# A change to a kernel

A Trainium2 kernel in Tile. Each change is traced through the code before it is run; then its result is given, and at the end why.

## The inputs

From the reference program:

~~~python
D_MODEL = 1024
BATCH = 1
SEQ = 2048
DEPTH = 1
D_INNER = D_MODEL
HEAD_DIM = 64
N_HEADS = D_INNER // HEAD_DIM
N_MIXERS = 2
GRID_W = 64
NA_ROWS = 8
NA_COLS = 16
NA_QBLOCK = 16
NA_KBLOCK = NA_QBLOCK + NA_COLS
DIL_PAIRS = ((128, 1), (512, 4), (2048, 16))
N_DIL_GROUPS = len(DIL_PAIRS)
RMS_EPS = 1e-6
NEG_INF = -1e30
kernel_name = "hybrid_natten_dilated_encoder"
_drawn_inputs = setup_inputs
def setup_inputs(seed: int = 0) -> dict:
    key = jax.random.key(seed)
    ks = jax.random.split(key, 10)
    f32 = jnp.float32
    n_in_a = 4 * D_INNER
    n_in_b = (3 * N_DIL_GROUPS + 1) * D_INNER
    return {
        "x": jax.random.normal(ks[0], (BATCH, SEQ, D_MODEL), f32),
        "norm_0": 1.0 + 0.02 * jax.random.normal(ks[1], (D_MODEL,), f32),
        "w_in_0": jax.random.normal(ks[2], (D_MODEL, n_in_a), f32) * D_MODEL ** -0.5,
        "rpb_0": 0.02 * jax.random.normal(ks[3], (N_HEADS, 2 * NA_ROWS - 1, 2 * NA_COLS - 1), f32),
        "w_out_0": jax.random.normal(ks[4], (D_INNER, D_MODEL), f32) * D_INNER ** -0.5,
        "norm_1": 1.0 + 0.02 * jax.random.normal(ks[5], (D_MODEL,), f32),
        "w_in_1": jax.random.normal(ks[6], (D_MODEL, n_in_b), f32) * D_MODEL ** -0.5,
        "w_out_1": jax.random.normal(ks[7], (D_INNER, D_MODEL), f32) * D_INNER ** -0.5,
        "norm_f": 1.0 + 0.02 * jax.random.normal(ks[8], (D_MODEL,), f32),
    }
def setup_inputs(seed=0):
    import zlib
    import numpy as np
    out = dict(_drawn_inputs(seed))
    spreads = {}
    factors = {'norm_0': 8.0, 'rpb_0': 24.106, 'norm_f': 8.985}
    for name, (base, spread) in spreads.items():
        noise = np.random.default_rng([zlib.crc32(name.encode()), seed]).standard_normal(out[name].shape)
        drawn = base * np.exp(spread * noise) if base else spread * noise
        out[name] = __import__('jax').numpy.asarray(drawn.astype(out[name].dtype))
    for name, factor in factors.items():
        out[name] = (out[name] * factor).astype(out[name].dtype)
    return out
~~~

## The kernel

This version passes the check below. Parts that the changes do not touch are left out, as marked.

~~~python
from contextlib import ExitStack
from types import SimpleNamespace
import numpy as np
import concourse.bass as bass
import concourse.tile as tile
from concourse import mybir
from concourse._compat import with_exitstack
from concourse.masks import make_identity
F32 = mybir.dt.float32
F32R = mybir.dt.float32r
BF16 = mybir.dt.bfloat16
I32 = mybir.dt.int32
AF = mybir.ActivationFunctionType
OP = mybir.AluOpType
PSUM = bass.MemoryType.PSUM
DRAM = bass.MemoryType.DRAM
S, D, H, HD = 2048, 1024, 16, 64
# ... lines 18 to 32 left out
FIRST = [0, 0, 1, 2, 3, 4, 5, 6]
# ... lines 34 to 36 left out
def bias_tables(rpb):
    out = []
    for t, (u0, u1) in enumerate(TYPE_ROWS):
        T = (0, 1, 3)[t]
        got = []
        for G in (1, 0):
            qr, col, strip, kr, c = np.ogrid[T * 8:T * 8 + 8, :8, :WIDE[G], T * 8 + u0:T * 8 + u1, :8]
            half = []
            for g in GROUPS[G]:
# ... lines 46 to 51 left out
                half.append(np.where(ok, b, np.float32(NEG)).reshape(NP, 2, 64, -1))
            got.append(np.concatenate(half, axis=2).transpose(0, 2, 1, 3).reshape(NP, 128, -1))
# ... lines 54 to 56 left out
    at, n = {}, 0
# ... lines 58 to 65 left out
def build(ctx, tc, x, xr, xt, wg, bias, w_out, n0, nf, out):
# ... lines 67 to 74 left out
    vsd = {f: dram.tile([4, 128, 512], F32, name=f"vsd{f}") for f in ("S1", "S4")}
    vsp = {f: dram.tile([4, 2, 128, 512], F32, name=f"vsp{f}") for f in ("S2", "S3")}
    vu1 = dram.tile([4, 128, 512], F32, name="vu1")
    wod = {f: dram.tile([128, 4, 2, 512], F32, name=f"wod{f}") for f in ("T1", "T2", "T3", "T4")}
# ... lines 79 to 89 left out
    def vh(shape, dt, nm):
# ... lines 91 to 93 left out
        return vhalf.pop(0)
# ... lines 95 to 98 left out
    mp = pool("mp", 10)
# ... lines 100 to 103 left out
    lp = pool("lp", 1)
    ev = pool("ev", 8)
# ... lines 106 to 110 left out
    z = ev([128, 512], BF16, "z")
    nc.vector.memset(z, 0.0)
    zp = bank(512, "zp")
    for _ in range(8):
# ... lines 115 to 125 left out
    def rsqrt(y, m, n):
# ... lines 127 to 129 left out
        nc.vector.tensor_scalar(y.bitcast(I32), h, -1, 0x5F3759DF, op0=OP.mult, op1=OP.add)
        for _ in range(3):
            nc.vector.tensor_tensor(a, y, y, OP.mult)
            nc.vector.scalar_tensor_tensor(a, a, -0.5, m, op0=OP.mult, op1=OP.mult)
            nc.vector.scalar_tensor_tensor(y, a, 1.5, y, op0=OP.add, op1=OP.mult)
    hh, hl = {}, {}
    rb = {}
# ... lines 137 to 140 left out
        kind, a, b = it
# ... lines 142 to 149 left out
    def use_item(it):
        kind, a, b = it
        state["event"] = clock[0]
        t = raws.pop(it)
# ... lines 154 to 183 left out
    def stats(c):
        ss = rows.pop(c)
        m = tiny.tile([128, 8], F32, name="m")[:, :4]
        nc.vector.tensor_tensor(m, ss[:, 0:8:2], ss[:, 1:8:2], OP.add)
        nc.vector.tensor_scalar(m, m, 1.0 / D, EPS, op0=OP.mult, op1=OP.add)
        rsqrt(rt[:, 4 * c:4 * c + 4], m, 4)
        if c < 2:
            nc.vector.tensor_scalar(rth[:, 4 * c:4 * c + 4], rt[:, 4 * c:4 * c + 4], 0.5, None, op0=OP.mult)
    dgs = {}
    def diagonal(c):
        dg = ev([128, 512], F32, "dg")
        for i in range(4):
            nc.vector.tensor_scalar(dg[:, i * 128:(i + 1) * 128], ident, rt[:, 4 * c + i:4 * c + i + 1], None,
                                    op0=OP.mult)
        dgs[c] = h, l = ev([128, 512], F32R, "dgh"), ev([128, 512], F32R, "dgl")
        nc.scalar.activation(h, dg, AF.Copy)
        nc.vector.tensor_tensor(l, dg, h.bitcast(F32), OP.subtract)
    def spread_rstd(c):
        p = bank(512, "prb")
        h, l = dgs.pop(c)
        nc.tensor.matmul(p, onesr, h, start=True, stop=False)
        nc.tensor.matmul(p, onesr, l, start=False, stop=True)
        rb[c] = rbp([128, 512], F32, "rb")
        if c < 2:
            nc.scalar.activation(lay("k", rb[c]), of("k", p), AF.Copy)
        else:
            nc.scalar.activation(rb[c], p, AF.Copy)
    def reorder_rstd(c):
        t = rbp([128, 512], F32, "rb")
        nc.scalar.activation(t.rearrange("p (s r c) -> p s r c", r=8, c=8),
                             rb[c].rearrange("p (r s c) -> p s r c", s=8, c=8), AF.Copy)
        rb[c] = t
# ... lines 216 to 221 left out
    for n, (k, j, ph, c) in enumerate(halves):
# ... lines 223 to 227 left out
    for n, (k, j, ph, c) in enumerate(halves):
# ... lines 229 to 241 left out
    def may_use(it):
        kind, a, b = it
        d = state["done_halves"]
        if kind == "w":
# ... lines 246 to 248 left out
            return sum(1 + (KINDS["v"] <= t[0] < KINDS["g"]) for t in live | {tiles_(a, b)}) <= 8
        if kind == "x":
            return sum(last_use["x", i] >= d for i in {i[2] for i in items[:state["used"]] if i[0] == "x"} - {b}) < 2
# ... lines 252 to 254 left out
    def load_ahead():
        while state["loaded"] < min(len(items), state["used"] + AHEAD):
# ... lines 257 to 259 left out
    def consume(n, asked=False, turn=False):
        for _ in range(n):
# ... lines 262 to 271 left out
    def need(it):
        while it in items[state["used"]:]:
# ... lines 274 to 281 left out
    def store(key, lag, f):
        n = len(later)
        while n and later[n - 1][0] > clock[0] + lag:
            n -= 1
        later.insert(n, (clock[0] + lag, key, f))
    def due(n):
        clock[0] += n
        while later and later[0][0] <= clock[0]:
            later.pop(0)[2]()
    written = set()
    def must(*keys):
        assert all(k in written for k in keys), keys
        for n in range(len(later) - 1, -1, -1):
            if later[n][1] in keys:
                for _ in range(n + 1):
                    later.pop(0)[2]()
                break
    def evac(kind, hp, c, p, then):
        tmp = ev([128, 512], F32, "tmp")
        nc.vector.tensor_tensor(lay(kind, tmp), of(kind, p), lay(kind, rb[c]), OP.mult)
        then.append(lambda: give(kind, hp, c, tmp))
    def give(kind, hp, c, t, bank_=False):
        while sum(e[1][0] in "kqg" for e in later) > 1:
            later.pop(0)[2]()
        s = slice(c * 512, c * 512 + 512)
        written.add((kind, hp, c))
        to, at = (lambda o: lay(kind, o), of(kind, t)) if bank_ else (lambda o: o, t)
        if kind == "g":
            sg = ev([128, 512], F32, "sg")
            nc.scalar.activation(to(sg), at, AF.Tanh, scale=0.5)
            nc.vector.scalar_tensor_tensor(to(sg), to(sg), 1.0, at, op0=OP.add, op1=OP.mult)
            store(("g", hp, c), 12, lambda: nc.sync.dma_start(sgd[hp][:, s], sg))
            return
        if bank_:
            t = ev([128, 512], F32, kind)
            nc.scalar.activation(to(t), at, AF.Copy, scale=HD ** -0.5 if kind == "q" else 1.0)
        elif kind == "q":
            nc.scalar.activation(t, t, AF.Copy, scale=HD ** -0.5)
        store((kind, hp, c), 12, lambda: nc.sync.dma_start((qd if kind == "q" else kd)[hp][:, s], t))
# ... lines 321 to 331 left out
            nc.tensor.matmul(p, wh[w, b][:, cols], hl[k, c], start=False, stop=False)
            yield 1
            nc.tensor.matmul(p, wl[w, b][:, cols], hh[k, c], start=False, stop=(k == NK - 1))
            if k % 4 == 3 and n == last_use["w", w]:
                freed.add((*w, b))
            yield 1
        return p
    def evac_v(u, t, p):
        v = ev([128, 512], F32, "v")
        nc.scalar.activation(v, p, AF.Copy, scale=rth[:, t:t + 1] if t < 8 else 0.5)
        dst = vd[u].rearrange("h n d -> n h d")[t * 128:t * 128 + 128]
        written.add(("v", u, t))
        store(("v", u, t), 8, lambda: nc.sync.dma_start(dst, v.rearrange("p (h d) -> p h d", h=4)))
    order7 = (1, 6, 2, 7, 5, 4, 3)
    uses = {1: ("A11", "B11"), 2: ("A12", "B21"), 3: ("S4", "B22"), 4: ("A22", "T4"),
            5: ("S1", "T1"), 6: ("S2", "T2"), 7: ("S3", "T3")}
    quarter = {"A11": 0, "A12": 1, "A21": 2, "A22": 3}
    def seven_products(us, c0, X1, also):
# ... lines 350 to 356 stand in the diff
            b = 512 * quarter[f]
            nc.sync.dma_start(A[n, f], wg[KINDS[k] + j, :, b:b + 512])
        def form(n, P):
            src = A[n, uses[P][0]]
            F[n, P] = t = wp([128, 2, 512], F32R, "f")
            nc.scalar.activation(t[:, 0], src, AF.Copy)
            nc.vector.tensor_tensor(t[:, 1], src, t[:, 0].bitcast(F32), OP.subtract)
        def sum_(n, f):
            a, b, o = {"S1": ("A21", "A22", OP.add), "S2": ("S1", "A11", OP.subtract),
                       "S3": ("A11", "A21", OP.subtract), "S4": ("A12", "S2", OP.subtract)}[f]
            A[n, f] = xp([128, 512], F32, "s") if f in ("S1", "S2") else A[n, {"S3": "A21", "S4": "A12"}[f]]
            nc.vector.tensor_tensor(A[n, f], A[n, a], A[n, b], o)
        def product(n, P):
            if P in (1, 6, 5):
                B[n, P] = bank(512, "pp")
                for Q in {1: (2,), 6: (7, 4), 5: (3,)}[P]:
                    B[n, Q] = B[n, P]
            x, t = X1[uses[P][1]], F.pop((n, P))
            for k in range(4):
                c = slice(k * 128, k * 128 + 128)
                for m in range(3):
                    nc.tensor.matmul(B[n, P], t[:, int(m == 2), c], x[k][int(m == 1)],
                                     start=P in (1, 6, 5) and k == 0 and m == 0, stop=k == 3 and m == 2,
                                     skip_group_check=True)
                    due(1)
        def keep(n, home=None):
            kind = us[n][0]
            U[n, 1] = home or ep([128, 512], F32, "p1")
            nc.scalar.activation(lay(kind, U[n, 1]), of(kind, B[n, 1]), AF.Copy)
        def add(n, i, P):
            kind = us[n][0]
            U[n, i] = xp([128, 512], F32, "u")
            nc.vector.tensor_tensor(lay(kind, U[n, i]), of(kind, B[n, P]), lay(kind, U[n, 1]), OP.add)
        def out_(n, a, c, P, u, then):
# ... lines 391 to 399 stand in the diff
                for f in ("A21", "A22", "A11"):
                    load_w(n + 2, f)
            if j == 0 and n + 1 <= last:
                load_w(n + 1, "A12")
            while made[0] < len(seq) and made[0] <= i + lead:
                form(*seq[made[0]])
                made[0] += 1
            f = {0: "S1", 1: "S2", 2: "S3", 4: "S4"}.get(j)
            if f and n + 1 <= last:
                sum_(n + 1, f)
        def after(n, P, then):
            kind, j = us[n]
            if P == 1:
                keep(n)
            elif P == 6:
                add(n, "2", 6)
            elif P == 2:
                if c0 == 0:
                    evac(kind, 2 * j, c0, B[n, 2], then)
                else:
                    then.append(lambda kind=kind, j=j, p=B[n, 2]: give(kind, 2 * j, c0, p, True))
            elif P == 7:
                add(n, "3", 7)
            elif P == 5:
                out_(n, 1, c0 + 1, 5, U[n, "3"], then)
            elif P == 4:
                out_(n, 1, c0, 4, U[n, 1], then)
            elif P == 3:
                out_(n, 0, c0 + 1, 3, U[n, "2"], then)
        def run():
            then = []
            for i, (n, P) in enumerate(seq):
                product(n, P)
                now, then = then, []
                after(n, P, then)
                for f in now:
                    f()
                ahead(i)
# ... lines 438 to 444 stand in the diff
        return g0[:, r:r + 1]
    def load_x(c0, f, k, to, cols=slice(0, 512)):
        r, c = int(f[1]) - 1, int(f[2]) - 1 + c0
        nc.sync.dma_start(to[:, cols], xt[(4 * r + k) * 128:(4 * r + k + 1) * 128, c * 512 + cols.start:c * 512 + cols.stop])
    def normed(f, c, k, t):
        nc.vector.scalar_tensor_tensor(t, t, gain(f, k), rb[c], op0=OP.mult, op1=OP.mult)
    def split_to(h, l, t, scale):
        if scale is None:
            nc.scalar.activation(h, t, AF.Copy)
            nc.vector.tensor_tensor(l, t, h.bitcast(F32), OP.subtract)
        else:
            nc.scalar.activation(h, t, AF.Copy, scale=scale)
            nc.vector.scalar_tensor_tensor(l, t, scale, h.bitcast(F32), op0=OP.mult, op1=OP.subtract)
    VR, W = {}, {}
    def load_v0(u, a, b, t=None, cols=slice(0, 512), by=nc.sync):
        key = u, a, b
        if key not in VR:
            VR[key] = t or raw([128, 512], F32, "raw")
        o = 512 * b
        by.dma_start(VR[key][:, cols], wg[KINDS["v"] + 2 * u + a, :, o + cols.start:o + cols.stop])
    def split_v(u, a, b, ks=(0, 1), by=None, fresh=True):
        t = VR[u, a, b].rearrange("p (k c) -> p k c", c=256)
        if ks[0] == 0 and (a == 0 if by is None else a == 1) and fresh:
# ... lines 468 to 470 left out
        if by is None:
# ... lines 472 to 484 left out
    w_of = {1: ((0, 0), (0, 1)), 2: ((0, 2), (0, 3)), 3: (("S4", 0), ("S4", 1)), 4: (("A22", 0), ("A22", 1)),
            5: (("S1", 0), ("S1", 1)), 6: (("S2", 0), ("S2", 1)), 7: (("S3", 0), ("S3", 1))}
    def load_s(q, *js):
        for j in js:
            if q in vsp:
# ... lines 490 to 492 left out
                for i, t in enumerate(W[q, b]):
# ... lines 494 to 496 left out
            nc.sync.dma_start(t, wg[KINDS["v"] + 2 + j % 2, :, 1024 + 512 * (j // 2):1536 + 512 * (j // 2)] if q == "A22" else vsd[q][j])
    def split_s(q, *js):
        for j in js:
# ... lines 500 to 503 left out
            split_to(h, l, VR.pop((q, j)).rearrange("p (k c) -> p k c", c=256), None)
    def part_of_values(p, X, P, i):
        o = slice(i * 128, i * 128 + 128)
        for k in range(4):
            x, w = X[uses[P][1]][k], [a[:, k % 2] for a in W[w_of[P][k // 2]]]
            for m, (a, b) in enumerate(((x[0], w[0]), (x[0], w[1]), (x[1], w[0]))):
# ... lines 510 to 512 left out
    def stage_one():
        us = [("k", j) for j in range(4)] + [(k, j) for j in range(4) for k in "qg"]
        X1 = {f: [(xs([128, 512], F32R, "h"), xs([128, 512], F32R, "l")) for _ in range(4)]
              for f in ("B11", "B21", "B22")}
        spot = mkp([128, 3, 512], F32, "spot")
        land = {f: [p([128, n], F32, "land")[:, :512] for _ in range(4)]
                for f, p, n in (("x22", xp, 512), ("x11", vh, 512))}
        land["x12"] = [rbp([128, 512], F32, "land") for _ in range(2)] + [kp([128, 960], F32, "land")[:, :512] for _ in range(2)]
        sixth = sixths()
        land["x21"] = [spot[:, k] for k in range(3)] + [lp([128, 512], F32, "land")]
        slots = {"T1": [(xs, 512)] * 8, "T2": [(mp, 512)] * 8, "T3": [(sp, 512)] * 2 + sixth,
                 "T4": [(mp, 512)] * 2 + [(qp, 512)] * 2 + [(vh, 512)] * 4}
        def load(f, *ks):
            for k in ks:
                load_x(0, f, k, land[f][k])
        def split(f, t, ks, scale=None):
            for k in ks:
                if f[0] == "T":
                    X1.setdefault(f, []).append(tuple(place_of(a) for a in slots[f][2 * k:2 * k + 2]))
                split_to(*X1[f][k], land[t][k], gain(scale, k) if isinstance(scale, str) else scale)
        rows_in = {}
        def load_rows(c, hs, p):
            for h in hs:
                t, j = 4 * c + h // 2, h % 2
                rows_in[t, j] = p([128, 512], F32, "row")
                nc.sync.dma_start(rows_in[t, j], xr[t * 128:t * 128 + 128, 512 * j:512 * j + 512])
        def square_rows(c, hs):
            for h in hs:
                t, j = 4 * c + h // 2, h % 2
                square(t, j, rows_in.pop((t, j)))
        VS = {}
        def value_rows(j):
            spot = mkp([128, 3, 512], F32, "vs")
            homes = [spot[:, k] for k in range(3)] + [kp([128, 960], F32, "vs")[:, :512]]
            a, b = j % 2, j // 2
            for f, u, h in (("A21", 1, 0), ("A22", 1, 2), ("A11", 0, 0), ("A12", 0, 2)):
                VS[f] = homes.pop()
                o = 512 * (b + h)
                nc.sync.dma_start(VS[f], wg[KINDS["v"] + 2 * u + a, :, o:o + 512])
        def value_sum(j, f):
            a, b, to, o = {"S1": ("A21", "A22", "A22", OP.add), "S3": ("A11", "A21", "A21", OP.subtract),
                           "S2": ("S1", "A11", "A11", OP.subtract), "S4": ("A12", "S2", "A12", OP.subtract)}[f]
# ... lines 555 to 558 left out
        def value_split(j, f):
            h, l = ev([128, 512], F32R, "vsh"), ev([128, 512], F32R, "vsl")
            split_to(h, l, VS[f], None)
            for i, s in enumerate((h, l)):
# ... lines 563 to 567 left out
        def square_more(m):
            for j, t in enumerate(more_rows.pop(m)):
                square(8 + m, j, t)
        E, C = 6, 42
# ... lines 572 to 575 left out
        seven = seven_products(us, 0, X1, None)[2]
        made = [0]
        def forms(to):
            while made[0] <= min(to, len(seq) - 1):
                seven.form(*seq[made[0]])
                made[0] += 1
        todo = {}
        def on(i, f, *a):
            todo.setdefault(i, []).append((f, a))
        then = []
        def step(i):
            n, P = seq[i]
            seven.product(n, P)
            now, then[:] = then[:], []
            if i >= 2 * E:
                seven.after(n, P, then)
            elif P == 1:
                seven.keep(n, kp([128, 960], F32, "p1")[:, :512] if n > 3 else accs[n - 2] if n > 1 else None)
            for f in now:
                f()
            for f, a in todo.pop(i, ()):
                f(*a)
        def first_values(k, ts=(0, 1, 2, 3)):
            x = X1["B%d1" % (k // 4 + 1)][k % 4]
            h, l = W[0, k // 2][0][:, k % 2], W[0, k // 2][1][:, k % 2]
            for m, (a, b) in enumerate(((x[0], h), (x[0], l), (x[1], h))):
# ... lines 602 to 607 left out
        def sums(*ks):
            for k in ks:
                a, b, c = land["x11"][k], land["x12"][k], land["x22"][k]
                nc.scalar.activation(b, b, AF.Copy, scale=gain("x12", k))
                nc.vector.scalar_tensor_tensor(c, c, gain("x22", k), b, op0=OP.mult, op1=OP.subtract)
                nc.vector.scalar_tensor_tensor(b, a, gain("x11", k), b, op0=OP.mult, op1=OP.subtract)
                nc.vector.scalar_tensor_tensor(a, a, gain("x11", k), c, op0=OP.mult, op1=OP.add)
        def sums4(*ks):
            for k in ks:
                d = land["x21"][k]
                nc.vector.scalar_tensor_tensor(d, d, gain("x21", k), land["x11"][k], op0=OP.mult, op1=OP.subtract)
        def first_out(n):
            kind, j = us[n]
            evac(kind, 2 * j, 0, seven.B[n, 2], then)
        parts_ = slice(0, 256), slice(256, 512)
        load_v0(0, 0, 0, cols=parts_[0], by=nc.scalar)
        load_x(0, "x11", 0, land["x11"][0], parts_[0])
        nc.scalar.activation(onesr, ones, AF.Copy)
        load_v0(0, 1, 0, cols=parts_[0])
        load_x(0, "x11", 0, land["x11"][0], parts_[1])
        load_v0(0, 0, 0, cols=parts_[1])
        load_v0(0, 1, 0, cols=parts_[1])
        load("x11", 1)
        for j in range(2):
            for a in range(2):
                load_v0(0, a, 1, cols=parts_[j])
            load("x11", 2 + j)
        for n in range(2):
            seven.load(n, "A11", qp)
        for a in range(2):
            load_v0(0, a, 2)
        load("x21", 0, 1)
        for k in range(4):
            if k == 0:
                for h in range(2):
                    if h == 0:
                        split_v(0, 1, 0, (0,), nc.vector)
                    split_to(*(t[:, parts_[h]] for t in X1["B11"][0]), land["x11"][0][:, parts_[h]], gain("x11", 0))
                    if h == 0:
                        split_v(0, 0, 0, (0,), fresh=False)
                    first_values(0, (2 * h, 2 * h + 1))
                continue
            b, i = divmod(k, 2)
            split_v(0, 0, b, (i,))
            split_v(0, 1, b, (i,))
            split("B11", "x11", (k,), "x11")
            if k == 1:
                for a in range(2):
                    load_v0(0, a, 3)
                load("x21", 2, 3)
                for n in (2, 3):
                    seven.load(n, "A11", sp)
                for j in range(4):
                    load("x12", j)
                    load("x22", j)
            first_values(k)
        forms(1)
# ... lines 665 to 670 stand in the diff
            nc.sync.dma_start(vu1[t], u)
        load_rows(0, range(8), mp)
# ... lines 673 to 681 stand in the diff
        for n in (2, 3):
# ... lines 683 to 763 stand in the diff
            for f in ("A21", "A22", "A11"):
                on(b + d[0], seven.load, n, f)
            on(b + d[1], seven.load, n, "A12")
            for i, f in zip(d[2:], ("S1", "S2", "S3", "S4")):
                on(b + i, seven.sum, n, f)
        for c in range(2):
            on(32, reorder_rstd, c)
        on(33, first_out, 4)
        on(34, first_out, 5)
        for m in range(8):
            on(C + 5 * m, ask_rows, m)
            on(C + 5 * m + 4, square_more, m)
            if m % 4 == 3:
                on(C + 5 * m + 4, stats, 2 + m // 4)
        for j in range(4):
            on(C + 9 * j, value_rows, j)
            for d, f in ((3, "S1"), (4, "S3"), (5, "S2"), (6, "S4")):
                on(C + 9 * j + d, value_sum, j, f)
            for d, f in ((7, "S3"), (8, "S2")):
                on(C + 9 * j + d, value_split, j, f)
# ... lines 784 to 788 left out
        def load_next(f):
            if f == "x11":
                spot2 = mkp([128, 3, 512], F32, "spot")
                L2[f] = [spot2[:, k] for k in range(3)] + [lp([128, 512], F32, "land")]
            else:
                L2[f] = [(xp if f == "x21" else vh)([128, 512], F32, "land") for _ in range(4)]
            for k in range(4):
                load_x(2, f, k, L2[f][k])
        def norm(f, *ks):
            for k in ks:
                normed(f, 2, k, L2[f][k])
        def split2(f, x, *ks):
            for k in ks:
                X2.setdefault(f, []).append((xs([128, 512], F32R, "h"), xs([128, 512], F32R, "l")))
                split_to(*X2[f][k], L2[x][k], None)
        N = len(seq)
        on(N - 8, load_u1)
        on(N - 6, diagonal, 2)
        on(N - 5, load_s, "S2", 0, 1)
        on(N - 4, spread_rstd, 2)
        on(N - 4, load_s, "S2", 2, 3)
        on(N - 3, load_s, "S3", 0, 1)
        on(N - 3, load_next, "x11")
        on(N - 2, diagonal, 3)
        on(N - 2, load_s, "S1", 0, 1, 2, 3)
# ... lines 814 to 820 stand in the diff
            nc.scalar.activation(v, v, AF.Copy, scale=rth[:, t:t + 1])
            dst = vd[u].rearrange("h n d -> n h d")[t * 128:t * 128 + 128]
            written.add(("v", u, t))
            store(("v", u, t), 8, lambda: nc.sync.dma_start(dst, v.rearrange("p (h d) -> p h d", h=4)))
        def late_value(P, i):
            if P in (6, 5):
                VB[P, i] = bank(512, "pv")
                for Q in {6: (7, 4), 5: (3,)}[P]:
                    VB[Q, i] = VB[P, i]
            p = VB[P, i]
            part_of_values(p, X1, P, i)
            if P in (6, 7):
                U = U2 if P == 6 else U3
                U[i] = (ev if P == 6 else xp)([128, 512], F32, "u%d" % P)
                nc.vector.tensor_tensor(U[i], p, U1[i], OP.add)
            else:
                give_v(int(P != 3), i if P == 4 else 4 + i, p, {5: U3, 4: U1, 3: U2}[P][i])
        plan = {
            (6, 0): [(load_next, "x21"), (spread_rstd, 3)],
            (6, 1): [(norm, "x11", 0, 1)],
            (6, 2): [(norm, "x11", 2, 3)],
            (6, 3): [(split2, "B11", "x11", 0, 1)],
            (7, 0): [(split_s, "S1", 0, 1)],
            (7, 1): [(split_s, "S1", 2, 3), (load_s, "A22", 0, 1)],
            (7, 2): [(split2, "B11", "x11", 2, 3), (load_s, "A22", 2, 3)],
            (7, 3): [(norm, "x21", 0, 1)],
            (5, 0): [(split_s, "A22", 0, 1), (load_s, "S4", 0, 1)],
            (5, 1): [(split_s, "A22", 2, 3), (load_s, "S4", 2, 3)],
            (5, 2): [(norm, "x21", 2, 3)],
            (5, 3): [(split2, "B21", "x21", 0, 1)],
            (4, 0): [(split_s, "S4", 0, 1), (load_v0, 0, 0, 0), (load_v0, 0, 1, 0)],
            (4, 1): [(split_s, "S4", 2, 3), (load_v0, 0, 0, 1), (load_v0, 0, 1, 1)],
            (4, 2): [(split2, "B21", "x21", 2, 3)],
            (4, 3): [],
            (3, 0): [(split_v, 0, 0, 0), (split_v, 0, 1, 0), (load_next, "x12"), (load_v0, 0, 0, 2), (load_v0, 0, 1, 2)],
# ... lines 856 to 867 left out
    def stage_two():
        x12, x11, x21 = L2["x12"], L2["x11"], L2["x21"]
        x22 = [xp([128, 512], F32, "land") for _ in range(4)]
        sixth = sixths()
        for k in range(4):
            load_x(2, "x22", k, x22[k])
        slots = {"T2": [(mp, 512)] * 8,
                 "T3": [(sp, 512)] * 2 + sixth[:5] + [(qp, 512)],
                 "T4": [(vh, 512)] * 4 + [(mp, 512)] * 2 + [sixth[5], (lp, 512)]}
        OW = {}
        def out_rows(k):
            def g():
                if k % 2:
                    spot = mkp([128, 3, 512], F32, "ow")
                    homes = [spot[:, i] for i in range(3)]
                else:
                    homes = [rbp([128, 512], F32, "ow") for _ in range(2)]
                homes += [kp([128, 960], F32, "ow")[:, :512] for _ in range(4 - len(homes))]
                for q, (r_, c_) in quarters.items():
                    OW[q] = homes.pop()
                    nc.sync.dma_start(OW[q], w_out[(4 * r_ + k) * 128:(4 * r_ + k + 1) * 128, c_ * 512:c_ * 512 + 512])
            return g
        def out_sum(k, f):
            def g():
                a, b = {"T1": ("B12", "B11"), "T3": ("B22", "B12"), "T2": ("B22", "B11"), "T4": ("B21", "B22")}[f]
                o = OW[{"T1": "B11", "T3": "B12", "T2": "B22", "T4": "B21"}[f]]
                nc.vector.tensor_tensor(o, OW[a], OW[b], OP.subtract)
            return g
        def out_split(k, f):
            def g():
                o = OW[{"T1": "B11", "T3": "B12", "T2": "B22", "T4": "B21"}[f]]
                h, l = ev([128, 512], F32R, "oh"), ev([128, 512], F32R, "ol")
                split_to(h, l, o, None)
                for i, s in enumerate((h, l)):
# ... lines 902 to 906 left out
        for k in range(4):
            n = 2 * k - 8
            for i, f in enumerate([out_rows(k), None, *o(k, "+1", "=1", "+3", "=3", "+2", "=2", "+4", "=4")]):
# ... lines 910 to 927 left out
        ahead, run, _ = seven_products(units_two, 2, X2, also)
        U1, U2, U3, B = {}, {}, {}, {}
        def half(to, ps, u):
            nc.vector.scalar_tensor_tensor(to, ps, 0.5, u, op0=OP.mult, op1=OP.add)
        def give_v(u, t, ps, add):
            v = ev([128, 512], F32, "v")
# ... lines 934 to 937 left out
        def values_product(P, i):
            if P in (1, 6, 5):
                B[P, i] = bank(512, "pv")
                for Q in {1: (2,), 6: (7, 4), 5: (3,)}[P]:
                    B[Q, i] = B[P, i]
            ps = B[P, i]
            part_of_values(ps, X2, P, i)
            if P == 1:
                U1[i] = ep([128, 512], F32, "u1") if i < 2 else kp([128, 960], F32, "u1")[:, :512]
                nc.scalar.activation(U1[i], ps, AF.Copy, scale=0.5)
            elif P == 2:
                evac_v(0, 8 + i, ps)
            elif P == 6:
                U2[i] = ev([128, 512], F32, "u2")
# ... lines 952 to 961 left out
        T3, T2 = {}, {}
# ... lines 963 to 965 left out
        def sum3(*ks):
            for k in ks:
                T3[k] = xs([128, 512], F32, "t3")
                nc.vector.tensor_tensor(T3[k], x22[k], x12[k], OP.subtract)
        def sum2(*ks):
            for k in ks:
                T2[k] = xs([128, 512], F32, "t2")
                nc.vector.tensor_tensor(T2[k], x11[k], T3[k], OP.add)
        def sum1(*ks):
            for k in ks:
                nc.vector.tensor_tensor(x12[k], x12[k], x11[k], OP.subtract)
        def sum4(*ks):
            for k in ks:
                nc.vector.tensor_tensor(x21[k], x21[k], T2[k], OP.subtract)
        def form(f, x, *ks):
            for k in ks:
# ... lines 982 to 985 left out
                X2.setdefault(f, []).append((h, l))
                split_to(h, l, x[k], None)
        all4 = (0, 1, 2, 3)
        plan = {
            (1, 0): [(split_v, 0, 0, 2), (split_v, 0, 1, 2)],
            (1, 1): [(split_v, 0, 0, 3), (split_v, 0, 1, 3), (norm, "x12", x12, *all4)],
            (1, 2): [(norm, "x22", x22, *all4)],
            (1, 3): [(sum3, *all4), (load_s, "S2", 0, 1)],
            (2, 0): [(sum2, *all4), (load_s, "S2", 2, 3)],
            (2, 1): [(form, "T2", T2, 0, 1)],
            (2, 2): [(form, "T2", T2, 2, 3)],
            (2, 3): [(form, "B22", x22, *all4), (load_s, "S3", 0, 1)],
            (6, 0): [(form, "T3", T3, 0, 1), (load_s, "S3", 2, 3)],
            (6, 1): [(form, "T3", T3, 2, 3), (load_s, "S1", *all4)],
            (6, 2): [(sum4, *all4)],
            (6, 3): [(sum1, *all4)],
            (7, 0): [(form, "T1", x12, 0, 1)],
            (7, 1): [(split_s, "S1", 0, 1)],
            (7, 2): [(split_s, "S1", 2, 3), (form, "T1", x12, 2, 3)],
            (7, 3): [(load_s, "A22", *all4)],
            (5, 0): [(form, "T4", x21, 0)],
            (5, 1): [(form, "T4", x21, 1), (split_s, "A22", 0, 1)],
            (5, 2): [(form, "T4", x21, 2), (split_s, "A22", 2, 3), (load_s, "S4", *all4)],
            (5, 3): [(form, "T4", x21, 3)],
            (4, 0): [(split_s, "S4", 0, 1)],
            (4, 1): [(split_s, "S4", 2, 3), (ahead, -9, -1), (ahead, -8, -1)],
# ... lines 1012 to 1023 left out
        X2["B12"] = X2["T1"]
# ... lines 1025 to 1030 left out
    def projections():
        for n, (kind, j, ph, c) in enumerate(halves):
            state["half"] = n
            w = (KINDS[kind] + j, ph)
            for a in range(2):
# ... lines 1036 to 1047 left out
                give(kind, 2 * j + a, c, p, True)
# ... lines 1049 to 1082 left out
    def load_bias(p, ty):
        n = (TYPE_ROWS[ty][1] - TYPE_ROWS[ty][0]) * 8
        a = sum(BIAS[:ty])
        fs = []
        for w in (3 * n, 3 * n, 4 * n):
            t = mp([128, 512], F32, "em")[:, :w]
            EM.setdefault((p, ty), []).append(t)
            fs.append(lambda t=t, a=a, w=w: nc.sync.dma_start(t, bias[p, :, a:a + w]))
# ... lines 1091 to 1095 left out
    def scores(i, between=None):
# ... lines 1097 to 1100 left out
        R = (r1 - r0) * 8
        for C in cs:
            pst = [bank(R * WIDE[C], f"s{s}") for s in range(2)]
            for h, g in enumerate(GROUPS[C]):
                c0 = 8 * FIRST[g]
                for s in range(2):
                    a = slice(s * 64, s * 64 + 64)
                    nc.tensor.matmul(pst[s][h * 64:h * 64 + 64], qt[a, g * 64:g * 64 + 64],
                                     kt[a, :r1 - r0, c0:c0 + 8 * WIDE[C]].rearrange("p r (s c) -> p s r c", c=8),
                                     start=True, stop=True)
            got.append((C, pst))
        ST[i] = st = tiny.tile([128, 12], F32, name="st")
        for j, (C, pst) in enumerate(got):
            X[i, C] = [xp([128, 512], F32, f"x{s}")[:, :R * WIDE[C]] for s in range(2)]
            for s in range(2):
                o = 2 * j + s
                nc.vector.tensor_tensor_reduce(X[i, C][s], pst[s], EM[p, ROW_TYPE[T]][C > 0][s], -1.0, 1e38,
# ... lines 1118 to 1120 left out
            for s in range(2):
                o = 2 * j + s
                nc.scalar.activation(X[i, C][s], X[i, C][s], AF.Exp, bias=st[:, o:o + 1], scale=-1.0,
                                     accum_out=st[:, 4 + o:5 + o])
    def normalise(i, both=False, between=None):
        st = ST.pop(i)
        nc.vector.reciprocal(st[:, 8:12], st[:, 4:8])
        for j, C in enumerate(pairs[i][2]):
            for s in range(2):
                o = 8 + 2 * j + s
                if both and j:
                    nc.vector.tensor_scalar(X[i, C][s], X[i, C][s], st[:, o:o + 1], None, op0=OP.mult)
                else:
                    nc.gpsimd.tensor_scalar(X[i, C][s], X[i, C][s], st[:, o:o + 1], 1.0, op0=OP.mult, op1=OP.mult)
# ... lines 1135 to 1137 left out
    def turns(m):
# ... lines 1139 to 1150 left out
        group = {g: C for C in range(4) for g in GROUPS[C]}
        lists = [sorted((group[g] // 2, n, s, strip, g) for (s, strip, g), n in spots.items() if n % 2 == h) for h in range(2)]
        for two in zip(*lists):
            for h, (late_, n, s, strip, g) in enumerate(two):
# ... lines 1155 to 1163 left out
    def values(m):
# ... lines 1165 to 1169 left out
        for C in range(4):
            X.pop((2 * m + C // 2, C))
# ... lines 1172 to 1178 left out
        og = ev([128, 512], F32, "og")
        nc.vector.tensor_tensor(og, o, SG.pop((p, T)), OP.mult)
        def keep():
# ... lines 1182 to 1184 left out
        store(("og", p, T), 4, keep)
    late = {}
    def late_loads():
        for j in range(2):
            nc.sync.dma_start(accs[j], bass.AP(tensor=nf.tensor, offset=nf.offset + 512 * j,
                                               ap=[[0, 128], [1, 512]]))
            store(("nf", j), 36, lambda j=j: nc.scalar.activation(accs[j], accs[j], AF.Copy, scale=float(D) ** 0.5 * NF_SCALE))
        late["nf"] = accs
    RES, G, Y = {}, {}, {}
    tiles = S // 128
# ... lines 1195 to 1215 left out
    def add_rows(n, j, ps):
        xr = RES.pop((n, j))
# ... lines 1218 to 1220 left out
        y, st = (raw if j and n < 3 else ev)([128, 512], F32, "y"), Y[n][1]
        Y[n][0][j] = y
        if n == tiles - 1:
# ... lines 1224 to 1226 left out
            for k, s in enumerate(cut):
                to = st[:, (j if k == 0 else 5):(j if k == 0 else 5) + 1]
                nc.scalar.activation(xr[:, s], y[:, s], AF.Square, scale=0.5 ** 0.5, accum_out=to)
# ... lines 1230 to 1234 left out
            w = ev([128, 512], F32, "yw")
            nc.vector.scalar_tensor_tensor(w, y, 0.5 ** 0.5 / NF_SCALE, late["nf"][j], op0=OP.mult, op1=OP.mult)
# ... lines 1237 to 1240 left out
        def square():
            nc.scalar.activation(xr, y, AF.Square, scale=0.5 ** 0.5, accum_out=st[:, j:j + 1])
            squared[0] += 1
            if n == tiles - 2:
                w = Y[n][0][j] = ev([128, 512], F32, "yw")
                nc.vector.scalar_tensor_tensor(w, y, 0.5 ** 0.5 / NF_SCALE, late["nf"][j], op0=OP.mult, op1=OP.mult)
        store(("y", n, j), 5, square)
    def finish(n):
        y, st = Y[n]
        h, r, a = st[:, 2:3], st[:, 3:4], st[:, 4:5]
        def root():
            if n == tiles - 1:
                nc.scalar.activation(h, st[:, 5:6], AF.Sqrt, bias=st[:, 7:8], scale=1.0)
                nc.vector.reciprocal(r, h)
                return
            if n >= PLAIN:
# ... lines 1257 to 1259 left out
                if n < tiles - 2:
                    nc.vector.tensor_scalar(r, r, 0.5 ** 0.5 / NF_SCALE, None, op0=OP.mult)
# ... lines 1262 to 1264 left out
            nc.vector.tensor_scalar(r.bitcast(I32), a.bitcast(I32), -1, 0x5EDFFFF9, op0=OP.mult, op1=OP.add)
            nc.vector.scalar_tensor_tensor(a, r, h, r, op0=OP.mult, op1=OP.mult)
            nc.vector.scalar_tensor_tensor(r, a, 0.5 * ROOT[1], r, op0=OP.subtract, op1=OP.mult)
            nc.vector.scalar_tensor_tensor(a, r, h, r, op0=OP.mult, op1=OP.mult)
            nc.vector.scalar_tensor_tensor(a, a, 10 / (3 * ROOT_K), a, op0=OP.subtract, op1=OP.mult)
            nc.vector.scalar_tensor_tensor(r, a, 5 / ROOT_K ** 2, r, op0=OP.add, op1=OP.mult)
        def scale():
            if n >= tiles - 2:
                nc.scalar.activation(y[0], y[0], AF.Copy, scale=r)
                nc.vector.tensor_scalar(y[1], y[1], r, None, op0=OP.mult)
            else:
                for j in range(2):
                    nc.vector.scalar_tensor_tensor(y[j], y[j], r, late["nf"][j], op0=OP.mult, op1=OP.mult)
# ... lines 1278 to 1281 left out
        if ended[0]:
            store(("y", n), 12, root)
            store(("y", n), 12 if n == tiles - 2 else 24, scale)
            store(("y", n), 44, send)
        else:
            roots.append((clock[0] + 8, n, root, scale, send))
    roots, rooted = [], []
    ended = [False]
    def run_roots(most=99):
        while roots and most and (roots[0][0] <= clock[0] or ended[0]):
            most -= 1
            _, n, root, scale, send = roots.pop(0)
            root()
            rooted.append((n, scale, send))
    def run_scales():
        while rooted:
            n, scale, send = rooted.pop(0)
            scale()
# ... lines 1300 to 1302 left out
    for k, (n, j) in enumerate(turns_):
        place.setdefault(n, k)
    ready = dict(loaded=2, split=1, res=RES_EARLY)
    def rows_due():
        n = ready["split"]
        return (n < ready["loaded"] and "turn" in ready and place[n] <= ready["turn"] + 3 and now() - late["loaded_at"][n] >= 40 \
                and sum(1 if hasattr(g, "rearrange") else 2 for g in G.values()) <= 6)
    def split_rows():
        n = ready["split"]
        if rows_due():
            split_og(n)
            ready["split"] += 1
            return True
    def outputs():
# ... lines 1317 to 1320 left out
        def ahead(k, i=0):
# ... lines 1322 to 1328 left out
            n = ready["split"]
            ready["turn"] = k
            if ended[0] and n < ready["loaded"] and place[n] <= k + 2 and now() - loaded_at[n] >= 28:
                split_og(n)
                ready["split"] += 1
        for k, (n, j) in enumerate(turns_):
            while n >= ready["loaded"]:
# ... lines 1336 to 1338 left out
            while n >= ready["split"]:
                split_og(ready["split"])
                ready["split"] += 1
            p = bank(512, "po")
            who = {slot(n // 4, q): q for q in range(NP)}
            for i in range(NK):
                gh, gl = G[n][i]
                q = who[i]
                while (q, j) not in woh:
# ... lines 1348 to 1357 left out
            while k >= ready["res"]:
# ... lines 1359 to 1364 left out
    A, F, B, U, R, T4 = {}, {}, {}, {}, {}, {}
    TF = {}
    plain_of = {"B11": (0, 0), "B21": (1, 0), "B22": (1, 1)}
    def land(where, homes):
        for (f, k, i), h in zip(where, homes):
            TF.setdefault(f, [[None, None] for _ in range(4)])[k][i] = h
            nc.sync.dma_start(h.bitcast(F32), wod[f][:, k, i])
    parts7 = [(f, k, i) for f in ("T3", "T1", "T4") for k in range(4) for i in range(2)]
    def land_first():
        spot = mkp([128, 3, 512], F32R, "t")
# ... lines 1375 to 1384 left out
    def load_rows_of(m, f, home=None):
# ... lines 1386 to 1447 left out
    def rows_by_seven():
        for f, (r, c) in plain_of.items():
            TF[f] = [(woh[4 * r + k, c], wol[4 * r + k, c]) for k in range(4)]
        E, LEAD = 3, 5
# ... lines 1452 to 1457 left out
        def on(i, f, *a):
            todo.setdefault(i, []).append((f, a))
# ... lines 1460 to 1610 left out
def kernel(**inputs):
# ... lines 1612 to 1630 left out
    args = [nc.dram_tensor(f"in_{n}_dram", a.shape, mybir.dt.from_np(a.dtype), kind="ExternalInput").ap()
            for n, a in arrays.items()]
    args.append(nc.dram_tensor("out_0_dram", (S, D), F32, kind="ExternalOutput").ap())
# ... lines 1634 to 1638 left out
~~~

## The check

Each version is built for the chip and then run in the instruction-level simulator with its race detector on. The run must end, and the outputs must be finite and agree with the reference within bounds. A version can fail by a data race, a semaphore race, a deadlock, NaN or inf, wrong values, a read of memory that it has not written, or a refusal by the build. The simulator fills memory that was never written with NaN and refuses most reads of bytes that still belong to an earlier tile. Tile gives a tile its slot at its first write; tiles of one tag take their slots in the order in which the code first writes them, while other ready work may be reordered; a deadlock over slots is found when the kernel is built.

## Change 1, to the kernel above

~~~diff
--- before.py
+++ after.py
@@ -350,7 +350,7 @@
         seq = [(n, P) for n in range(len(us)) for P in order7]
         last = len(us) - 1
         A, F, B, U = {}, {}, {}, {}
-        made = [0]
+        made, held = [0], []
         def load_w(n, f, home=raw):
             A[n, f] = home([128, 512], F32, "raw")
             k, j = us[n]
@@ -391,9 +391,17 @@
             kind, j = us[n]
             tmp = ev([128, 512], F32, "tmp")
             nc.vector.tensor_tensor(lay(kind, tmp), of(kind, B[n, P]), lay(kind, u), OP.add)
-            if c0 == 0:
-                nc.gpsimd.tensor_tensor(tmp, tmp, rb[c], OP.mult)
+            def scale():
+                if c0 == 0:
+                    nc.gpsimd.tensor_tensor(tmp, tmp, rb[c], OP.mult)
+            if c0 == 0 and c not in rb:
+                held.append(lambda: (scale(), give(kind, 2 * j + a, c, tmp)))
+                return
+            scale()
             then.append(lambda: give(kind, 2 * j + a, c, tmp))
+        def scale_held():
+            while held:
+                held.pop(0)()
         def ahead(i, lead=6):
             n, j = divmod(i, 7)
             if j == 5 and n + 2 <= last:
@@ -438,7 +446,7 @@
                 also(n - last, i - 7 * n)
             for f in then:
                 f()
-        parts = SimpleNamespace(load=load_w, form=form, sum=sum_, product=product, keep=keep, after=after, B=B)
+        parts = SimpleNamespace(load=load_w, form=form, sum=sum_, product=product, keep=keep, after=after, scale_held=scale_held, B=B)
         return ahead, run, parts
     def gain(f, k):
         r = 4 * (int(f[1]) - 1) + k
@@ -665,6 +673,8 @@
         split_v(0, 0, 2)
         split_v(0, 1, 2)
         split("B21", "x21", (0, 1), "x21")
+        for n in range(2):
+            seven.load(n, "A12")
         for t in range(4):
             u = ev([128, 512], F32, "u1v")
             nc.scalar.activation(u, ps[t], AF.Copy)
@@ -673,9 +683,6 @@
         step(0)
         split_v(0, 0, 3)
         split_v(0, 1, 3)
-        for n in range(2):
-            seven.load(n, "A12")
-        load_rows(1, range(4), ev)
         split("B21", "x21", (2, 3), "x21")
         step(1)
         forms(3)
@@ -683,81 +690,86 @@
             seven.load(n, "A12", sp)
         for n in (4, 5):
             seven.load(n, "A11")
+        load_rows(1, range(4), ev)
+        load_rows(1, range(4, 6), mp)
         for k in range(4, 8):
             first_values(k)
             split("B22", "x22", (k - 4,), "x22")
             sums(k - 4)
-            if k > 4:
-                forms((4, 5, 7)[k - 5])
-        square_rows(0, range(8))
+            if k == 5:
+                forms(5)
+            if k > 5:
+                square_rows(0, range(4 * k - 24, 4 * k - 20))
+        forms(7)
         stats(0)
         step(2)
         for n in (4, 5):
             seven.load(n, "A12", sp)
-        square_rows(1, range(4))
-        load_rows(1, range(4, 8), mp)
+        load_rows(1, range(6, 8), mp)
         step(3)
+        forms(9)
         for t in range(4):
             evac_v(0, t, ps[t])
-        forms(9)
-        diagonal(0)
-        split("T1", "x12", (0, 1), -1.0)
-        step(4)
         for n in range(2):
             for f in ("A21", "A22"):
                 seven.load(n, f)
+        diagonal(0)
+        step(4)
+        square_rows(1, range(4))
+        split("T1", "x12", (0, 1), -1.0)
+        step(5)
         split("T1", "x12", (2, 3), -1.0)
+        forms(11)
         square_rows(1, range(4, 8))
-        stats(1)
-        step(5)
+        step(6)
+        for n in range(2):
+            for f in ("S1", "S2"):
+                seven.sum(n, f)
+        split("T2", "x11", (0, 1))
+        step(7)
+        split("T2", "x11", (2, 3))
+        step(8)
         spread_rstd(0)
-        forms(11)
-        split("T2", "x11", (0, 1))
-        step(6)
-        split("T2", "x11", (2, 3))
-        diagonal(1)
+        forms(12)
+        step(9)
+        forms(13)
         first_out(0)
         first_out(1)
-        step(7)
-        seven.sum(0, "S1")
-        seven.sum(0, "S2")
+        stats(1)
+        step(10)
+        split("T3", "x22", (0, 1))
+        for n in range(2):
+            seven.sum(n, "S3")
+        forms(14)
         first_out(2)
-        step(8)
-        spread_rstd(1)
-        forms(12)
-        seven.sum(1, "S1")
-        seven.sum(1, "S2")
-        split("T3", "x22", (0, 1))
-        step(9)
-        forms(13)
+        step(11)
         split("T3", "x22", (2, 3))
+        forms(15)
         first_out(3)
-        step(10)
-        seven.sum(0, "S3")
-        seven.sum(1, "S3")
-        forms(14)
         def t4(*ks):
             sums4(*ks)
             split("T4", "x21", ks)
-        t4(0)
-        step(11)
-        t4(1)
-        forms(15)
-        on(12, t4, 2)
-        on(13, t4, 3)
+        for k in range(4):
+            on(12 + k, t4, k)
+        on(13, diagonal, 1)
+        on(15, spread_rstd, 1)
+        on(16, seven.scale_held)
         on(14, seven.sum, 0, "S4")
         on(16, seven.sum, 1, "S4")
         def ask_pair(a):
             spot = mkp([128, 3, 512], F32, "raw")
-            for n, f, home in ((a, "A21", spot[:, 0]), (a, "A22", spot[:, 1]), (a, "A11", spot[:, 2]), (a + 1, "A11", None)):
-                seven.load(n, f, lp if home is None else lambda *_, home=home: home)
+            for i, f in enumerate(("A21", "A22", "A11")):
+                seven.load(a, f, lambda *_: spot[:, i])
         for a in (2, 4):
             p, b = 5 * a + 2, a + 1
-            on(p + 3, ask_pair, a)
-            for i, n, f in ((4, b, "A21"), (4, b, "A22"), (5, a, "A12"), (6, b, "A12")):
-                on(p + i, seven.load, n, f)
-            for i, n, f in ((6, a, "S1"), (6, a, "S2"), (7, b, "S1"), (7, b, "S2"), (8, a, "S3"), (9, b, "S3"), (12, a, "S4"), (14, b, "S4")):
-                on(p + i, seven.sum, n, f)
+            d = (14, 13, 16, 17, 17, 16, 19, 20, 22, 24) if a == 2 else (23, 24, 26, 28, 25, 27, 28, 30, 32, 34)
+            on(d[0], ask_pair, a)
+            for f in ("A21", "A22", "A11"):
+                on(d[1], seven.load, b, f)
+            for i, n in ((2, a), (3, b)):
+                on(d[i], seven.load, n, "A12")
+            for i, n, f in ((4, a, "S1"), (4, a, "S2"), (5, b, "S1"), (5, b, "S2"), (6, a, "S3"), (7, b, "S3"), (8, a, "S4"), (9, b, "S4")):
+                on(d[i], seven.sum, n, f)
         for n in range(E, len(us)):
             b = C + 7 * (n - E)
             d = (-9, -6 if n == E else -7, -7, -6, -5, -3)
@@ -814,7 +826,7 @@
         on(N - 1, load_s, "S3", 2, 3)
         for i in range(2 * E, N):
             step(i)
-            forms(i + (4 if i < C - 8 else 5 if i < C - 5 else 6))
+            forms(i + (4 if i < 17 else 5 if i < 21 else 6))
         def give_v(u, t, p, add):
             v = ev([128, 512], F32, "v")
             nc.vector.tensor_tensor(v, p, add, OP.add)
~~~

### Trace

1. The hunks in order.
- `seven_products`: a `held` list appears. `out_` puts the GpSimd multiply by `rb[c]` into `scale()` and defers it when `c not in rb`. `scale_held` drains the list.
- `parts` exports `scale_held`.
- The `A12` loads of units 0 and 1 (tag of `raw`) move ahead of the `u1v` evacuation.
- `load_rows(1, range(4), ev)` moves down; rows 4 and 5 go to `mp` before the k loop, rows 6 and 7 after step 2. Squares of chunk 0 move into the loop.
- Steps 3 to 11: `diagonal(0)`, `spread_rstd(0)`, the splits, sums, `stats(1)` and `first_out` are re-placed. `diagonal(1)` goes to 13, `spread_rstd(1)` to 15, `scale_held` to 16.
- `ask_pair` loads three quarters of unit a into an `mkp` spot; unit b takes three `raw` tiles instead of two plus `lp`. Two tables `d` give the times.
- The form lead becomes 4, 5 and 6 with bounds 17 and 21.

2. Closures. `scale` closes over `tmp`, `c` and `rb`, all local to one `out_` call or fixed, so each held lambda has its own values. `lambda *_: spot[:, i]` reads the loop variable late, but `load_w` calls `home(...)` inside the same trip, so `i` is right. The shape is [128, 512].

3. Is `rb[1]` present when read? `step(i)` runs `seven.after` first, then the `todo` list. `spread_rstd(1)` runs in the `todo` of 15. An `out_` with c = 1 at step 15 or before is held and drained at 16; one at 16 or later finds `rb[1]`. Nothing is held after the drain at 16, so nothing is lost. P = 4 uses c = 0, and `spread_rstd(0)` runs after step 8. `first_out(0)` follows step 9. `reorder_rstd` stays at 32, well after the drain, so the held multiply reads the natural order. GpSimd touches only SBUF here.

4. Statistics. In the loop k = 6 squares rows 0 to 3 and k = 7 rows 4 to 7 (`range(4 * k - 24, 4 * k - 20)`), all eight before `stats(0)`. Chunk 1 rows 0 to 3 are squared after step 4, rows 4 to 7 after step 5, and `stats(1)` comes after step 9. `diagonal(1)` at 13 reads `rt` after that. `evac_v(0, t, ...)` needs `rth` columns 0 to 3, from `stats(0)`.

5. The line that builds `seq` in `stage_one` is left out. Schedules constrain it: steps 12 to 21, 22 to 31 and 32 to 41 serve pairs (0,1), (2,3), (4,5). Before the change, S3 of unit 3 was made at 21, when form 25 is made (offset 3). Question: in pair 4 the new table puts S3 of unit 5 at 30, where `forms(i + 6)` reaches 36, offset 4; form 35 is made at 29. If offset 3 were (b, 7), `A[5, "S3"]` would be missing. If the order were 6, 6, 7, 7, 5, 5, the first P = 5 would fall at step 16, and `held` would never be filled. A P = 5 of unit a at offset 3, step 15, fits both the held list and the new table, with (b, 7) at offset 4. The printed lines favour this order but do not prove it.

6. Pair 2 under that order. `ask_pair(2)` is at 14, unit 3 loads at 13, `A12` at 16 and 17. S1 and S2 of unit 3 at 16, of unit 2 at 17. `forms(22)` at 17 runs after the `todo` of 17, so S2 of unit 2 exists. Form 23 is at 18. S3 of unit 2 at 19 meets form 24 at 19; S3 of unit 3 at 20 meets form 25 or 26 (made at 20 and 21). S4 at 22 and 24 meets forms 28 and 30, the same indices as before the change (24 + 4, 26 + 4).

7. Pair 4. Spot at 23, unit 5 at 24, `A12` at 26 and 28. S1, S2 of unit 4 at 25, before form 32 at 26. Unit 5 at 27, form 33 at 27. S3 of unit 4 at 28, form 34 at 28. S4 at 32 and 34, forms 38 and 40. Every sum reads quarters already loaded.

8. Lead against units from 6 on. For n = 6, b = 42: `A11` is loaded at 33 and form 42 is now made at 36. S2 is at 36, form 43 at 37. `A12` is loaded at 36, form 44 at 38. S3 at 37 and S4 at 39 keep their old times, with the old lead of 6 from 37 on. Closed.

9. `ev`, 8 slots. Four rows stay live until after step 4, and four `v` tiles follow step 3: exactly 8. `diagonal(0)` then asks for a ninth before step 4. The `v` stores come from `due` inside `product` of step 4, later in code. They depend only on `v`, so the scheduler can issue them while `dg` waits. No older `ev` tile visibly needs a newer one: the four `v` are first written before `dg`. It is a stall, not a cycle.

10. `mp`, 10 slots. Eight rows of chunk 0 plus rows 4 and 5 make 10; rows 6 and 7 wait for squares that depend on no newer `mp` tile. Later T2 takes 8 and T4 takes 2, exactly 10, after all rows are squared.

11. `raw`. Pair 2 holds A21, A22, A11 of unit 3 and two A12: 5 tiles. The older ones (units 0 and 1) free through forms up to 21, which need nothing from units 2 and 3. Pair 4 is alike. The count of `raw` is left out; earlier, units 0 and 1 already hold 2 `A12` and 4 `A21`/`A22`, 6 at once.

12. `xp`. The x22 landing tiles (4) plus S1 and S2 of units 0 and 1 (4) precede the T3 split, as before: 8. Around step 17: U2 of 0 and 1, U3 of 1, four sums: 7. Around 27: U2 of 2 and 3, U3 of 3, four sums: 7. No growth over 8.

13. `mkp` and `rbp`. The spot at 14 follows `t4(2)` in the list of 14, and `x21[2]` is the last part of the old spot. The second at 23 waits at worst for a form of unit 2, which needs nothing from unit 4. `rb` tiles follow the T1 splits that free `x12`.

14. PSUM. At `spread_rstd(0)`: product banks of units 0 to 4 plus `prb`, 6. With unit 5, 7. At step 15: units 4 and 5, two for P = 6, one for P = 5, `prb`: 6. Eight banks hold them. The Trainium skill warns of engines meeting in one bank × quadrant; each `prb` is its own bank tile, and the order inside a tile follows its dependencies.

15. Operands of the products. T2 is complete before step 8, T3 before step 12, T1 before 6, T4 at 15, ahead of any P = 4. `B21` is complete before step 1.

16. Weighing. The riskiest new access is the read of `rb[1]` by the multiplies; `if c0 == 0 and c not in rb` with `on(16, seven.scale_held)` closes it. The remaining doubts are the unseen `seq`, where S3 of unit 5 comes late, and unseen slot counts. The held list speaks for an order in which the late S3 is in time. The forecast is a pass.

Verdict before the run: it passes the check (chance of passing: 82 in 100).

### Result

The version passed the check. It also gave the right result on a Trainium2 chip.

## Why change 1 passed

A near version deadlocked:

~~~text
DeadlockException: Deadlock detected!
Tile t_732 (needed by I-734, InstActivation from kernel.py::461) is waiting for a slot of tag 'mp' of pool 'mp' (bufs=10); all of that tag's slots are held by row_452, row_454, row_584, row_586, t_708, t_709, t_712, t_713, t_728, t_729.
If the tiles on a line above must be live at the same time, raise bufs= for their tag or give some of them another tag.
  line 1646, in kernel: with tile.TileContext(nc) as tc:
~~~

From that version to this one:

~~~diff
--- before.py
+++ after.py
@@ -721,4 +721,5 @@
         split("T1", "x12", (2, 3), -1.0)
         forms(11)
+        square_rows(1, range(4, 8))
         step(6)
         for n in range(2):
@@ -728,5 +729,4 @@
         step(7)
         split("T2", "x11", (2, 3))
-        square_rows(1, range(4, 8))
         step(8)
         spread_rstd(0)
~~~

The place that the message names is pool `mp`, with 10 slots. Chunk 1 puts its last four half-rows there through `load_rows(1, range(4, 6), mp)` and `load_rows(1, range(6, 8), mp)`. T2 then takes eight tiles, `"T2": [(mp, 512)] * 8`. Four rows plus eight tiles is 12, so at least two rows must be released before T2 is complete.

In the passing version `square_rows(1, range(4, 8))`, which consumes those rows, stands after `forms(11)` and before both T2 splits. T2 then takes eight slots, leaving the two that T4 takes from `mp`.

The near version placed that call after `split("T2", "x11", (2, 3))`. Its message lists four `row_` tiles and six `t_` tiles, together 10, while I-734 waits to give `t_732`, the seventh T2 tile, a slot. The release of the rows lies in squares written later in the code. Why the scheduler did not bring those squares forward is not printed; likely they stand behind the waiting activation. The deciding rule, that a tile takes a slot at first write and needs an earlier holder released, comes from the check's text and the message.

The deferred multiply is safe by `on(16, seven.scale_held)`, which follows `on(15, spread_rstd, 1)`.

The trace in hindsight. The forecast was right. Step 10 decided the slot question: ten `mp` slots, with T2 and T4 filling exactly 10 "after all rows are squared". It did not say that moving the squares past the T2 splits would deadlock. Step 3 closed the new read of `rb[1]`. Steps 5, 6 and 7 rested on the left-out `seq`; steps 11, 12 and 14 on left-out pool sizes or an inferred order. The build settles that the ninth `ev` tile of step 9 causes no deadlock, and that `raw`, `xp` and the banks suffice; the pass settles that every form found its sum.

To carry over. When a change re-times loads that borrow a pool's slots, count that tag's holders at each later first write, and check that the reads releasing enough of them stand before the burst that needs the slots, or can be issued while it waits.
